# A change to a kernel

A Trainium2 kernel in Tile. Each change is traced through the code before it is run; then its result is given, and at the end why.

## The reference

~~~python
import jax, jax.numpy as jnp
from jax import lax
import numpy as np
D_MODEL = 2048
BATCH = 1
SEQ = 512
DEPTH = 2
PLE_DIM = 256
EPS = 1e-6
MIX = D_MODEL
CHUNK = 128
A_HEAD = 128
A_WIDTH = MIX // 4
A_HEADS = A_WIDTH // A_HEAD
B_GROUP = 128
B_WIDTH = MIX // 4
B_GROUPS = B_WIDTH // B_GROUP
CONV_W = 3
C_WIDTH = MIX - A_WIDTH - B_WIDTH
C_V = 128
C_HEADS = C_WIDTH // C_V
C_NOPE = 128
C_ROPE = 64
KV_RANK = 512
ROPE_BASE = 10000.0
Q_BLOCK = 128
IN_SPLITS = (A_WIDTH, A_WIDTH, A_WIDTH,
             B_WIDTH, B_WIDTH, B_WIDTH, B_WIDTH,
             C_HEADS * (C_NOPE + C_ROPE), KV_RANK, C_ROPE, C_WIDTH)
IN_WIDTH = 3 * A_WIDTH + 4 * B_WIDTH + C_HEADS * (C_NOPE + C_ROPE) + KV_RANK + C_ROPE + C_WIDTH
kernel_name = 'hybrid_sgu_shortconv_mla_encoder'
def rms_norm(x, g):
    x32 = x.astype(jnp.float32)
    y = x32 * lax.rsqrt(jnp.mean(x32 * x32, axis=-1, keepdims=True) + EPS)
    return y.astype(x.dtype) * g
def rope_tables(positions):
    inv = 1.0 / (ROPE_BASE ** (jnp.arange(0, C_ROPE, 2, dtype=jnp.float32) / C_ROPE))
    ang = positions.astype(jnp.float32)[..., None] * inv
    return jnp.cos(ang), jnp.sin(ang)
def apply_rope(x, cos, sin):
    half = x.shape[-1] // 2
    x1, x2 = x[..., :half], x[..., half:]
    out = jnp.concatenate([x1 * cos - x2 * sin, x2 * cos + x1 * sin], axis=-1)
    return out.astype(x.dtype)
def spatial_gating(u, v, z, v_gain, w_s, b_s):
    bsz, s_len, _ = u.shape
    v = rms_norm(v.reshape(bsz, s_len, A_HEADS, A_HEAD), v_gain)
    vc = v.reshape(bsz, s_len // CHUNK, CHUNK, A_HEADS, A_HEAD)
    s = jnp.einsum('hnm,bkmhc->bknhc', w_s, vc) + b_s.T[None, None, :, :, None]
    return u * s.reshape(bsz, s_len, A_WIDTH) * jax.nn.silu(z)
def short_conv(gate_b, gate_c, h, z, conv_w, conv_b):
    s_len = h.shape[1]
    pad = CONV_W // 2
    xp = jnp.pad(gate_c * h, ((0, 0), (pad, pad), (0, 0)))
    y = conv_b + sum(xp[:, j:j + s_len] * conv_w[j] for j in range(CONV_W))
    return gate_b * y * jax.nn.silu(z)
def latent_attention(q, c_kv, k_rope, z, cos, sin, kv_gain, w_ukv, qn_g, qr_g, kn_g, kr_g):
    bsz, s_len, _ = q.shape
    q = q.reshape(bsz, s_len, C_HEADS, C_NOPE + C_ROPE)
    q_nope = rms_norm(q[..., :C_NOPE], qn_g)
    q_rope = apply_rope(rms_norm(q[..., C_NOPE:], qr_g), cos[:, :, None], sin[:, :, None])
    kv = (rms_norm(c_kv, kv_gain) @ w_ukv).reshape(bsz, s_len, C_HEADS, C_NOPE + C_V)
    k_nope = rms_norm(kv[..., :C_NOPE], kn_g)
    v = kv[..., C_NOPE:]
    k_r = apply_rope(rms_norm(k_rope, kr_g), cos, sin)
    scale = (C_NOPE + C_ROPE) ** -0.5
    n_blk = s_len // Q_BLOCK
    def to_blocks(t):
        return jnp.moveaxis(t.reshape(bsz, n_blk, Q_BLOCK, *t.shape[2:]), 1, 0)
    def attend(blk):
        qn, qr = blk
        s = jnp.einsum('bqhd,bkhd->bhqk', qn, k_nope) + jnp.einsum('bqhr,bkr->bhqk', qr, k_r)
        w = jax.nn.softmax(s.astype(jnp.float32) * scale, axis=-1).astype(v.dtype)
        return jnp.einsum('bhqk,bkhd->bqhd', w, v)
    o = lax.map(attend, (to_blocks(q_nope), to_blocks(q_rope)))
    o = jnp.moveaxis(o, 0, 1).reshape(bsz, s_len, C_WIDTH)
    return o * jax.nn.silu(z)
def setup_inputs(seed: int = 0) -> dict:
    key = jax.random.key(seed)
    ks = jax.random.split(key, 24)
    f32 = jnp.float32
    def nrm(k, shape, scale):
        return jax.random.normal(k, shape, f32) * scale
    def gain(k, shape):
        return 1.0 + 0.01 * jax.random.normal(k, shape, f32)
    return {
        'x': jax.random.normal(ks[0], (BATCH, SEQ, D_MODEL), f32),
        'p': jax.random.normal(ks[1], (DEPTH, BATCH, SEQ, PLE_DIM), f32),
        'positions': jnp.broadcast_to(jnp.arange(SEQ, dtype=jnp.int32), (BATCH, SEQ)),
        'attn_norm': gain(ks[2], (DEPTH, D_MODEL)),
        'w_in': nrm(ks[3], (DEPTH, D_MODEL, IN_WIDTH), D_MODEL ** -0.5),
        'sgu_norm': gain(ks[4], (DEPTH, A_HEADS, A_HEAD)),
        'w_spatial': nrm(ks[5], (DEPTH, A_HEADS, CHUNK, CHUNK), CHUNK ** -0.5),
        'b_spatial': gain(ks[6], (DEPTH, A_HEADS, CHUNK)),
        'conv_w': nrm(ks[7], (DEPTH, CONV_W, B_WIDTH), CONV_W ** -0.5),
        'conv_b': nrm(ks[8], (DEPTH, B_WIDTH), 0.01),
        'kv_norm': gain(ks[9], (DEPTH, KV_RANK)),
        'w_ukv': nrm(ks[10], (DEPTH, KV_RANK, C_HEADS * (C_NOPE + C_V)), KV_RANK ** -0.5),
        'q_nope_norm': gain(ks[11], (DEPTH, C_NOPE)),
        'q_rope_norm': gain(ks[12], (DEPTH, C_ROPE)),
        'k_nope_norm': gain(ks[13], (DEPTH, C_NOPE)),
        'k_rope_norm': gain(ks[14], (DEPTH, C_ROPE)),
        'out_norm': gain(ks[15], (DEPTH, MIX)),
        'w_out': nrm(ks[16], (DEPTH, MIX, D_MODEL), MIX ** -0.5),
        'ple_norm': gain(ks[17], (DEPTH, D_MODEL)),
        'w_ple_gate': nrm(ks[18], (DEPTH, D_MODEL, D_MODEL), D_MODEL ** -0.5),
        'w_ple_proj': nrm(ks[19], (DEPTH, PLE_DIM, D_MODEL), PLE_DIM ** -0.5),
    }
def reference(x, p, positions, attn_norm, w_in, sgu_norm, w_spatial, b_spatial, conv_w, conv_b,
              kv_norm, w_ukv, q_nope_norm, q_rope_norm, k_nope_norm, k_rope_norm,
              out_norm, w_out, ple_norm, w_ple_gate, w_ple_proj):
    cos, sin = rope_tables(positions)
    split_pts = [int(c) for c in np.cumsum(IN_SPLITS)[:-1]]
    out_pts = [A_WIDTH, A_WIDTH + B_WIDTH]
    h = x
    for i in range(DEPTH):
        hn = rms_norm(h, attn_norm[i])
        proj = hn @ w_in[i]
        (a_u, a_v, a_z, b_b, b_c, b_h, b_z, c_q, c_kv, c_kr, c_z) = jnp.split(proj, split_pts, axis=-1)
        y_a = spatial_gating(a_u, a_v, a_z, sgu_norm[i], w_spatial[i], b_spatial[i])
        y_b = short_conv(b_b, b_c, b_h, b_z, conv_w[i], conv_b[i])
        y_c = latent_attention(c_q, c_kv, c_kr, c_z, cos, sin, kv_norm[i], w_ukv[i],
                               q_nope_norm[i], q_rope_norm[i], k_nope_norm[i], k_rope_norm[i])
        g_a, g_b, g_c = jnp.split(out_norm[i], out_pts)
        y = jnp.concatenate([rms_norm(y_a, g_a), rms_norm(y_b, g_b), rms_norm(y_c, g_c)], axis=-1)
        h = h + y @ w_out[i]
        gate = jax.nn.sigmoid(rms_norm(h, ple_norm[i]) @ w_ple_gate[i])
        h = h + gate * (p[i] @ w_ple_proj[i])
    return h
_drawn_inputs = setup_inputs
def setup_inputs(seed=0):
    import zlib
    import numpy as np
    out = dict(_drawn_inputs(seed))
    spreads = {}
    factors = {'attn_norm': 3.048,
     'sgu_norm': 23.067,
     'b_spatial': 23.205,
     'conv_b': 8.0,
     'kv_norm': 5.831,
     'q_nope_norm': 8.0,
     'q_rope_norm': 8.0,
     'k_nope_norm': 8.0,
     'k_rope_norm': 8.0,
     'out_norm': 5.685,
     'ple_norm': 64.0}
    for name, (base, spread) in spreads.items():
        noise = np.random.default_rng([zlib.crc32(name.encode()), seed]).standard_normal(out[name].shape)
        drawn = base * np.exp(spread * noise) if base else spread * noise
        out[name] = __import__('jax').numpy.asarray(drawn.astype(out[name].dtype))
    for name, factor in factors.items():
        out[name] = (out[name] * factor).astype(out[name].dtype)
    return out
~~~

## The kernel

This version passes the check below. Parts that the changes do not touch are left out, as marked.

~~~python
import math
from contextlib import ExitStack
import numpy as np
import concourse.bass as bass
import concourse.tile as tile
from concourse import mybir
from concourse.masks import make_identity
from concourse._compat import with_exitstack
F32 = mybir.dt.float32
F32R = mybir.dt.float32r
I32 = mybir.dt.int32
AF = mybir.ActivationFunctionType
ALU = mybir.AluOpType
AX = mybir.AxisListType
P = 128
S = 512
NT = S // P
D = 2048
KD = D // P
DEPTH = 2
HEADS = 8
NPAIR = HEADS // 2
NOPE, ROPE, VD = 128, 64, 128
HALF = ROPE // 2
RANK = 512
KR = RANK // P
KP = 2
EPS = 1e-6
SCALE = (NOPE + ROPE) ** -0.5
OFF_U, OFF_V, OFF_ZA = 0, 512, 1024
OFF_B, OFF_C, OFF_H, OFF_ZB = 1536, 2048, 2560, 3072
OFF_Q = 3584
OFF_KV = OFF_Q + HEADS * (NOPE + ROPE)
OFF_KR = OFF_KV + RANK
OFF_ZC = OFF_KR + ROPE
G512 = [OFF_ZA, OFF_U, OFF_ZB, OFF_C, OFF_H, OFF_B, OFF_ZC, OFF_ZC + 512]
I_ZA, I_U, I_ZB, I_C, I_H, I_B, I_ZC0, I_ZC1 = range(8)
FQ = 2 * (NOPE + ROPE)
FK = FQ + HALF
C_ATTN, C_PLE, C_OUT, C_KVN, C_QN, C_KN, C_CW, C_CB, C_BS = 0, 16, 32, 48, 52, 53, 54, 66, 70
NCOL = 74
R_SGU, R_QR, R_KR = 0, 512, 576
NROW = 640
INV_FREQ = [
# ... lines 45 to 49 left out
    0.003162277862429619, 0.0023713738191872835, 0.0017782794311642647, 0.0013335214462131262,
    0.0010000000474974513, 0.0007498941849917173, 0.000562341301701963, 0.00042169648804701865,
    0.0003162277862429619, 0.0002371373848291114, 0.00017782794020604342, 0.0001333521504420787,
]
TURNS = {2.0 ** 16: 0.37835047045272496, 2.0 ** 2: 0.6366197723675814}
NU = 60
ST, FN = (2, 2, 2, 1, 1), (1, 1, 0, 1, 0)
def _chunks(value, bits, n):
    out, rest = [], value
    for i in range(1, n + 1):
        step = 2.0 ** (-bits * i)
        c = math.floor(rest / step) * step
        out.append(c)
        rest -= c
    return out, rest
@with_exitstack
def trunk(ctx, tc, xT, pT, pos, freq, pars, rows, wsp, wckv, wv, w512, wq0, wq, wkv, wout, wgate, wple, outT):
    nc = tc.nc
    v, a, g, pe, sync = nc.vector, nc.scalar, nc.gpsimd, nc.tensor, nc.sync
    cst = ctx.enter_context(tc.tile_pool(name="cst", bufs=1))
    lay = ctx.enter_context(tc.tile_pool(name="lay", bufs=1))
    sml = ctx.enter_context(tc.tile_pool(name="sml", bufs=4))
    wst = ctx.enter_context(tc.tile_pool(name="wst", bufs=3))
    tmp = ctx.enter_context(tc.tile_pool(name="tmp", bufs=2))
    big = ctx.enter_context(tc.tile_pool(name="big", bufs=NU))
    psp = ctx.enter_context(tc.tile_pool(name="psp", bufs=8, space=bass.MemoryType.PSUM))
    drp = ctx.enter_context(tc.tile_pool(name="drp", bufs=1, space=bass.MemoryType.DRAM))
    cnt = [0]
    def nm(s):
        cnt[0] += 1
        return f"{s}{cnt[0]}"
    def U(s, dt=F32):
        return big.tile([P, S], dt, tag="u", name=nm(s))
    def T(s, tag, dt=F32):
        return tmp.tile([P, S], dt, tag=tag, name=nm(s), bufs=2)
    BANKS = {"mm": 2, "s": 3, "o": 1, "tr": 2}
    def bank(tag="tr"):
        return psp.tile([P, S], F32, tag=tag, name=nm(tag), bufs=BANKS[tag])
    def small(n, s="sm"):
        return sml.tile([P, n], F32, tag=f"{s}{n}", name=nm(s))
    W2, HS = 2 * S, S // 2
    ident = cst.tile([P, P], F32, name="ident")
    make_identity(nc, ident)
    ones = cst.tile([P, P], F32, name="ones")
    g.memset(ones, 1.0)
    mhalf = cst.tile([P, 32], F32, name="mhalf")
    g.memset(mhalf, -0.5)
    par = cst.tile([P, DEPTH * NCOL], F32, name="par")
    sync.dma_start(par, pars)
    warm = cst.tile([P, 1], F32, name="warm")
    a.activation(out=warm, in_=ones[:, 0:1], func=AF.Square)
    hdram = drp.tile([KD, P, S], F32, name="hdram")
    ydram = drp.tile([8, P, S], F32, name="ydram")
    mdram = drp.tile([KD, P, S], F32, name="mdram")
    def split(src, gain=None, hi=None, lo=None):
        if gain is None:
            a.copy(hi, src)
            v.tensor_tensor(out=lo, in0=src, in1=hi.bitcast(F32), op=ALU.subtract)
        else:
            a.activation(out=hi, in_=src, func=AF.Copy, scale=gain)
            v.scalar_tensor_tensor(out=lo, in0=src, scalar=gain, in1=hi.bitcast(F32),
                                   op0=ALU.mult, op1=ALU.subtract)
    def splitU(src, gain=None):
        hi, lo = U("hi", F32R), U("lo", F32R)
        split(src, gain, hi, lo)
        return hi, lo
    def wtile(s, tag, dt=F32):
        return wst.tile([P, W2], dt, tag=tag, name=nm(s), bufs={"R": 4, "raw": 4, "whi": 3, "wlo": 3}[tag])
    def parts(raw, n, tags=("whi", "wlo")):
        hi, lo = wtile("whi", tags[0], F32R), wtile("wlo", tags[1], F32R)
        split(raw[:, :n], None, hi[:, :n], lo[:, :n])
        return hi, lo
    def weight(load, n=2 * S, tags=("whi", "wlo")):
        raw = wtile("raw", "raw")
        load(raw)
        return parts(raw, n, tags)
    def kview(w, i, n, ft):
        return w.rearrange("p (f i c) -> p f i c", f=4, i=2)[:, :, i, :] if ft else w[:, i * n:(i + 1) * n]
    def like(ps, ft):
        return ps.rearrange("p (f c) -> p f c", f=4) if ft else ps
    def mm3(out, lh, ll, rh, rl, start, stop, **kw):
        pe.matmul(out, lh, rh, start=start, stop=False, **kw)
        pe.matmul(out, lh, rl, start=False, stop=False, **kw)
        pe.matmul(out, ll, rh, start=False, stop=stop, **kw)
    def ftload(w, u):
        return lambda raw: sync.dma_start(raw.rearrange("p (q c) -> p q c", q=2),
                                          w[2 * u:2 * u + 2].rearrange("q p c -> p q c"))
    class Stat:
        def __init__(self):
            self.acc = None
        def add(self, src):
            if self.acc is None:
                self.acc = tmp.tile([P, S], F32, tag="acc", name=nm("acc"), bufs=1)
                a.activation(out=self.acc, in_=src, func=AF.Square)
            else:
                sq = T("sq", "e2")
                a.activation(out=sq, in_=src, func=AF.Square)
                v.tensor_tensor(out=self.acc, in0=self.acc, in1=sq, op=ALU.add)
        def mean(self, n, eps=EPS):
            ps = bank()
            for t in range(NT):
                pe.matmul(ps[:, t:t + 1], self.acc[:, t * P:(t + 1) * P], ones[:, 0:1], start=True, stop=True)
            m = small(NT, "mean")
            v.tensor_scalar(out=m, in0=ps[:, 0:NT], scalar1=1.0 / n, scalar2=eps, op0=ALU.mult, op1=ALU.add)
            return m
    def rpow(m, n, out=None):
        r = small(n, "rs") if out is None else out
        g.tensor_tensor(out=r, in0=m, in1=mhalf[:, 0:n], op=ALU.pow)
        return r
    def rroot(m, n, count):
        g.tensor_scalar(out=m, in0=m, scalar1=1.0 / count, scalar2=EPS, op0=ALU.mult, op1=ALU.add)
        return rpow(m, n)
    def tokrow(r):
        d = T("diag", "e1")
        v.tensor_tensor(out=blocks(d), in0=ident.unsqueeze(1).to_broadcast([P, NT, P]),
                        in1=r.unsqueeze(2).to_broadcast([P, NT, P]), op=ALU.mult)
        ps = bank()
        pe.matmul(ps, ones, d, start=True, stop=True)
        rt = lay.tile([P, S], F32, tag="rT", name=nm("rT"), bufs=2)
        a.copy(rt, ps)
        return rt
    def blocks(t, n=4):
        return t.rearrange("p (b c) -> p b c", b=n)
    def scaled(x, r, n):
        x3 = blocks(x, n)
        v.tensor_tensor(out=x3, in0=x3, in1=r.unsqueeze(2).to_broadcast(list(x3.shape)), op=ALU.mult)
    def tables(res):
        W = NT * HALF
        pi = cst.tile([P, NT], I32, name="pi")
        g.dma_start(pi, pos)
        fr = cst.tile([P, HALF], F32, name="fr")
# ... lines 181 to 183 left out
        def w(s):
            return tmp.tile([P, W], F32, tag="rp", name=nm(s), bufs=4)
        def rnd(src, unit, s):
            m = 1.5 * 2.0 ** 23 * unit
            r = w(s)
            v.tensor_scalar(out=r, in0=src, scalar1=m, scalar2=None, op0=ALU.add)
            v.tensor_scalar(out=r, in0=r, scalar1=m, scalar2=None, op0=ALU.subtract)
            return r
# ... lines 192 to 228 left out
        sin = cst.tile([P, W], F32, name="sin")
# ... lines 230 to 233 left out
        cos = cst.tile([P, W], F32, name="cos")
        a.activation(out=cos, in_=ab, func=AF.Sin)
        res.extend((cos, sin))
    def rope_gains(row, cos, sin, scale, s):
        out = []
        for t, half in ((cos, 0), (sin, 1), (cos, 1), (sin, 0)):
            if isinstance(s, str):
                o = lay.tile([P, NT, HALF], F32, tag=f"{s}{len(out)}", name=nm(s))
# ... lines 242 to 249 left out
    def rope(x, tabs, nh, outs):
        c1, s2, c2, s1 = tabs
        def b(t):
            return t.unsqueeze(2).to_broadcast([P, NT, nh, HALF])
        x1, x2 = x[:, :, :, 0:HALF], x[:, :, :, HALF:ROPE]
        for lo, (xa, ta, xb, tb, op) in ((0, (x1, c1, x2, s2, ALU.subtract)), (HALF, (x2, c2, x1, s1, ALU.add))):
            m1 = tmp.tile([P, NT, nh, HALF], F32, tag="rp", name=nm("rp"), bufs=4)
            m2 = tmp.tile([P, NT, nh, HALF], F32, tag="rp", name=nm("rp"), bufs=4)
            v.tensor_tensor(out=m1, in0=xa, in1=b(ta), op=ALU.mult)
            v.tensor_tensor(out=m2, in0=xb, in1=b(tb), op=ALU.mult)
            for h in range(nh):
                v.tensor_tensor(out=outs[h][:, :, :, lo:lo + HALF],
                                in0=m1[:, :, h].unsqueeze(2).to_broadcast([P, NT, 2, HALF]),
                                in1=m2[:, :, h].unsqueeze(2).to_broadcast([P, NT, 2, HALF]), op=op)
    def transpose4(src):
        ps = bank()
        for t in range(NT):
            pe.transpose(ps[:, t * P:(t + 1) * P], src(t), ident)
        return ps
    col = lambda i, c: par[:, i * NCOL + c:i * NCOL + c + 1]
    class Operand:
        def __init__(self):
            self.x11, self.x21, self.x2, self.sa, self.sb = {}, {}, {}, {}, {}
        def put(self, k, src, gain):
            if k < KD // 2:
                for d, o in ((self.x11, 0), (self.x21, HS)):
                    t = U("xp", F32R)
                    split(src[:, o:o + HS], gain, t[:, 0:HS], t[:, HS:S])
                    d[k] = t
            else:
                self.x2[k - KD // 2] = splitU(src, gain)
        def plain(self, k, t):
            if k < KD // 2:
                x, o = (self.x11[k], t * P) if t < 2 else (self.x21[k], (t - 2) * P)
                return x[:, o:o + P], x[:, HS + o:HS + o + P]
            h, l = self.x2[k - KD // 2]
            return h[:, t * P:(t + 1) * P], l[:, t * P:(t + 1) * P]
        def combine(self, j, src, L):
            xa, xb = T("xa", "e1"), T("xb", "e5")
            for x, k in ((xa, j), (xb, j + KD // 2)):
                g.dma_start(x, src[k])
                a.activation(out=x, in_=x, func=AF.Copy, scale=col(L, C_ATTN + k))
            lo, up = slice(0, HS), slice(HS, S)
            v.tensor_tensor(out=xb[:, up], in0=xb[:, up], in1=xa[:, up], op=ALU.subtract)
            v.tensor_tensor(out=xa[:, up], in0=xa[:, lo], in1=xa[:, up], op=ALU.subtract)
            v.scalar_tensor_tensor(out=xa[:, lo], in0=xb[:, up], scalar=-1.0, in1=xa[:, lo],
                                   op0=ALU.mult, op1=ALU.subtract)
            v.scalar_tensor_tensor(out=xb[:, lo], in0=xa[:, lo], scalar=-1.0, in1=xb[:, lo],
                                   op0=ALU.mult, op1=ALU.subtract)
            self.sa[j], self.sb[j] = splitU(xa), splitU(xb)
        def get(self, name, k, t):
            o = t * P
            if name == "A11":
                x = self.x11[k]
                return x[:, o:o + P], x[:, HS + o:HS + o + P]
            d, off = {"A12": (self.x2, 0), "A22": (self.x2, HS), "S2": (self.sa, 0), "S3": (self.sa, HS),
                      "S4": (self.sb, 0), "S1": (self.sb, HS)}[name]
            h, l = d[k]
            return h[:, off + o:off + o + P], l[:, off + o:off + o + P]
    st = Stat()
    X = Operand()
    def load0(k):
        t = T("x", "e7")
        a.dma_start(t, xT[k])
        X.put(k, t, col(0, C_ATTN + k))
        st.add(t)
    trig = []
    for L in range(DEPTH):
        C = lambda c: col(L, c)
        row = lay.tile([P, NROW - R_QR], F32, tag="row", name=nm("row"))
        g.dma_start(row, rows[L, R_QR:].partition_broadcast(P))
        src = xT if L == 0 else hdram
        def ft(gi):
            def load(kk, raw):
                o = slice(kk % 2 * HS, (kk % 2 + 1) * HS)
                sync.dma_start(raw.rearrange("p (f c) -> p f c", f=4),
                               w512[L, gi, :, kk // 2, :, o].rearrange("f p c -> p f c"))
            return load, True
        def rowsof(*pieces):
            n = sum(p[2] for p in pieces)
            def load(kk, raw):
                d = raw[:, :2 * n].rearrange("p (i c) -> p i c", i=2)
                at = 0
                for w, o, c in pieces:
                    sync.dma_start(d[:, :, at:at + c], w[2 * kk:2 * kk + 2, :, o:o + c].rearrange("i p c -> p i c"))
                    at += c
            return load, False
        def spill(s):
            return drp.tile([NT, P, S], F32, name=nm(s))
        def fetch(dst, sp, c):
            g.dma_start(dst.rearrange("p (t c) -> p t c", t=NT), sp[:, :, c].rearrange("t p c -> p t c"))
        pb = {("c", t): bank(tg) for t, tg in zip(range(NT), ("mm", "mm", "tr", "tr"))}
        pb.update({("h", t): bank(tg) for t, tg in zip(range(NT), ("s", "s", "s", "o"))})
        blk = {"c": I_C, "h": I_H}
        def first(b):
            raw = wtile("raw", "raw")
            hi, lo = wtile("whi", "whi", F32R), wtile("wlo", "wlo", F32R)
            for i in range(2):
                sync.dma_start(kview(raw, i, S, True),
                               w512[L, blk[b], :, 0, :, i * P:(i + 1) * P].rearrange("f p c -> p f c"))
                split(*(kview(x, i, S, True) for x in (raw,)), None, kview(hi, i, S, True), kview(lo, i, S, True))
            return hi, lo
# ... lines 352 to 371 left out
        rN = lay.tile([P, NT], F32, tag="rN", name=nm("rN"))
        rpow(st.mean(D), NT, rN)
        rM = lay.tile([P, NT], F32, tag="rM", name=nm("rM"))
# ... lines 375 to 382 left out
        SLOTS = [("mm", "mm"), ("s", "s"), ("s", "o")]
        turn = [0]
        def pair(b0, b1, n, out, step):
# ... lines 386 to 389 left out
            def product(bk, name, w, kk, first=False):
                wh, wl = w
                for i in range(2):
                    for t in range(2):
                        ah, al = X.get(name, 2 * kk + i, t)
                        mm3(like(bk[t][:, :n], ftl), ah, al, kview(wh, i, n, ftl), kview(wl, i, n, ftl),
                            first and kk + i == 0, kk == KK - 1 and i == 1, skip_group_check=True)
                step()
            def pr(raw):
                return parts(raw, n2)
            def load(ld, kk, tag="raw"):
                raw = wtile("raw", tag)
                ld(kk, raw)
                return raw
            def add(x, y):
                v.tensor_tensor(out=x[:, :n2], in0=x[:, :n2], in1=y[:, :n2], op=ALU.add)
            def copied(bk, tag, r, o):
                cp = [T("ev", tag)[:, :n] for _ in range(2)]
                for t in range(2):
                    a.activation(out=cp[t], in_=bk[t][:, :n], func=AF.Copy, scale=r[:, o + t:o + t + 1])
                return cp
            def plus(cp, bk, r, o):
                for t in range(2):
                    v.scalar_tensor_tensor(out=cp[t], in0=bk[t][:, :n], scalar=r[:, o + t:o + t + 1], in1=cp[t],
                                           op0=ALU.mult, op1=ALU.add)
            bx = [bank(t) for t in tx]
            R = []
# ... lines 417 to 462 left out
            for t in range(2):
                out(0, 2 + t, c7[t])
        tasks = []
        def step(n=1):
            while tasks and n:
                try:
                    next(tasks[0])
                    n -= 1
                except StopIteration:
                    tasks.pop(0)
        def to(*sps):
            def out(j, t, x):
                sp, n = sps[j]
                g.dma_start(sp[t][:, :n], x[:, :n])
            return out
        def combos(ks):
            for k in ks:
                X.combine(k, src, L)
                yield
        bd, zbd, ud, zad, vd, ckd = (spill(s) for s in ("bd", "zbd", "ud", "zad", "vd", "ckd"))
        qd = [spill("qd") for _ in range(NPAIR)]
        zcd = [spill("zcd") for _ in range(2)]
        rows_ab = {}
        ycd = drp.tile([4, P, S], F32, name=nm("ycd"))
        cols = [slice(f * P, (f + 1) * P) for f in range(4)]
        def get(s, sp, f):
            x = U(s)
            fetch(x, sp, cols[f])
            return x
        def task_conv():
            x = get("ch", chd, 0)
            yield
            yield
            yield
            for f in range(4):
                w = lambda j: C(C_CW + 4 * j + f)
                ps = transpose4(lambda t: x[:, t * P:(t + 1) * P])
                y = U("yc")
                a.activation(out=y, in_=ps, func=AF.Identity, scale=w(1), bias=C(C_CB + f))
                yield
                v.scalar_tensor_tensor(out=y[:, 1:S], in0=ps[:, 0:S - 1], scalar=w(0), in1=y[:, 1:S],
                                       op0=ALU.mult, op1=ALU.add)
                if f < 3:
                    x = get("ch", chd, f + 1)
                yield
                v.scalar_tensor_tensor(out=y[:, 0:S - 1], in0=ps[:, 1:S], scalar=w(2), in1=y[:, 0:S - 1],
                                       op0=ALU.mult, op1=ALU.add)
                g.dma_start(ycd[f], y)
                yield
                yield
        def task_b():
            st_b = Stat()
            b, z = get("b", bd, 0), get("zb", zbd, 0)
            yield
            yield
            yield
            for f in range(4):
                a.activation(out=z, in_=z, func=AF.Silu)
                y = U("yb")
                g.dma_start(y, ycd[f])
                yield
                v.tensor_tensor(out=b, in0=b, in1=z, op=ALU.mult)
                if f < 3:
                    z = get("zb", zbd, f + 1)
                yield
                yield
                ps = transpose4(lambda t: b[:, t * P:(t + 1) * P])
                v.tensor_tensor(out=y, in0=y, in1=ps, op=ALU.mult)
                g.dma_start(ydram[4 + f], y)
                if f < 3:
                    b = get("b", bd, f + 1)
                yield
                st_b.add(y)
                yield
                yield
            rows_ab[4] = tokrow(rpow(st_b.mean(512), NT))
        def task_a():
            ss = small(2 * NT, "ssa")
            for half in range(2):
                for hp in range(2):
                    c = slice(hp * HS, (hp + 1) * HS)
                    def get(s, sp):
                        x = U(s)
                        g.dma_start(x.rearrange("p (t c) -> p t c", t=2),
                                    sp[2 * half:2 * half + 2, :, c].rearrange("t p c -> p t c"))
                        return x
                    y, z, vl = get("u", ud), get("za", zad), get("vn", vd)
                    yield
                    yield
                    yield
                    a.activation(out=z, in_=z, func=AF.Silu)
                    yield
                    v.tensor_tensor(out=y, in0=y, in1=z, op=ALU.mult)
                    vh = U("vh", F32R)
                    a.copy(vh, vl)
                    yield
                    v.tensor_tensor(out=vl.bitcast(F32R), in0=vl, in1=vh.bitcast(F32), op=ALU.subtract)
                    wsh, wsl = weight(lambda raw: sync.dma_start(raw[:, 0:HS], wsp[L][:, c]), HS)
                    four = lambda x: x.rearrange("p (t h c) -> p t h c", t=2, h=2)
                    yield
                    ps = bank()
                    for h in range(2):
                        m = slice(h * P, (h + 1) * P)
                        mm3(ps[:, h * HS:(h + 1) * HS].rearrange("p (t c) -> p t c", t=2), wsh[:, m], wsl[:, m],
                            four(vh)[:, :, h, :], four(vl.bitcast(F32R))[:, :, h, :], True, True)
                    for h in range(2):
                        yh = four(y)[:, :, h, :]
                        v.scalar_tensor_tensor(out=yh, in0=ps[:, h * HS:(h + 1) * HS].rearrange("p (t c) -> p t c", t=2),
                                               scalar=C(C_BS + 2 * hp + h), in1=yh, op0=ALU.add, op1=ALU.mult)
                    yield
                    for t in range(2):
                        i = (2 * half + t) * 2 + hp
                        a.activation(out=ps[:, t * HS:(t + 1) * HS], in_=y[:, t * HS:(t + 1) * HS], func=AF.Square,
                                     accum_out=ss[:, i:i + 1])
                    yield
                    ps = bank()
                    for h in range(2):
                        for t in range(2):
                            o = (2 * h + t) * P
                            pe.transpose(ps[:, o:o + P], four(y)[:, t, h, :], ident)
                    x = U("ya")
                    a.copy(x, ps)
                    g.dma_start(ydram[2 * hp:2 * hp + 2, :, half * HS:(half + 1) * HS].rearrange("h p s -> p h s"),
                                x.rearrange("p (h s) -> p h s", h=2))
                    yield
            m = small(NT, "mean")
            s2 = ss.rearrange("p (t h) -> p t h", h=2)
            v.tensor_tensor(out=m, in0=s2[:, :, 0], in1=s2[:, :, 1], op=ALU.add)
            rows_ab[0] = tokrow(rroot(m, NT, 512))
# ... lines 592 to 614 left out
        qtab, ktab = [], []
        def task_kr():
            xk, sq = U("xk")[:, 0:NT * ROPE], U("sq")
            for i in range(2):
                g.dma_start(blocks(xk)[:, :, i * HALF:(i + 1) * HALF], qd[i][:, :, FQ:FK].rearrange("t p c -> p t c"))
            qtab.extend(rope_gains(row[:, 0:ROPE], *trig, SCALE, "qt"))
            yield
            kt = U("kt")
            ktab.extend(rope_gains(row[:, R_KR - R_QR:], *trig, 1.0, kt))
            yield
            yield
            a.activation(out=sq[:, 0:NT * ROPE], in_=xk, func=AF.Square)
            m = small(4, "ms")
            v.tensor_reduce(out=m, in_=blocks(sq[:, 0:NT * ROPE]), axis=AX.X, op=ALU.add)
            r = rroot(m, NT, ROPE)
            yield
            scaled(xk, r, NT)
            d = sq.rearrange("p (t d c) -> p t d c", t=NT, d=2)
            rope(xk.rearrange("p (t h c) -> p t h c", t=NT, h=1), ktab, 1, [d])
            yield
            ps = transpose4(lambda t: d[:, t].rearrange("p d c -> p (d c)"))
            krh, krl = U("krh", F32R), U("krl", F32R)
            a.copy(krh, ps)
            v.tensor_tensor(out=krl[0:ROPE], in0=ps[0:ROPE], in1=krh[0:ROPE].bitcast(F32), op=ALU.subtract)
            g.memset(krl[ROPE:P].bitcast(F32), 0.0)
            keys.extend((krh, krl))
        def task_ck():
            for f in range(KR):
                x = T("ck", "e7")
                fetch(x, ckd, slice(f * P, (f + 1) * P))
                for _ in range(8 if f == 0 else 2):
                    yield
                ps = transpose4(lambda t: x[:, t * P:(t + 1) * P])
                ck.append(splitU(ps, C(C_KVN + f)))
        ys = [None] * KD
        def task_y():
            order = (4, 5, 6, 7, 0, 1, 2, 3)
            got = {}
            def get(i):
                if i < len(order):
                    got[i] = U("y")
                    g.dma_start(got[i], ydram[order[i]])
            get(0)
            get(1)
            yield
            for i, k in enumerate(order):
                y = got.pop(i)
                get(i + 2)
                yield
                v.tensor_tensor(out=y, in0=y, in1=rows_ab[k // 4 * 4], op=ALU.mult)
                ys[k] = splitU(y, C(C_OUT + k))
                yield
        def drain():
            while tasks:
                step()
        tasks.extend((combos((6, 7)), task_conv()))
        pair(ft(I_B), ft(I_ZB), 512, to((bd, 512), (zbd, 512)), step)
        drain()
        tasks.append(task_b())
        pair(ft(I_U), ft(I_ZA), 512, to((ud, 512), (zad, 512)), step)
        if L == 0:
            tasks.append(tables(trig))
        pair(rowsof((wv[L], 0, 512)), rowsof((wckv[L], 0, 512)), 512, out_v, step)
        drain()
        tasks.extend((task_a(), task_kr()))
        pair(rowsof((wq0[L], 0, FK)), rowsof((wq[L, 0], 0, FQ), (wq0[L], FK, HALF)), FK,
             to((qd[0], FK), (qd[1], FK)), step)
        pair(rowsof((wq[L, 1], 0, FQ)), rowsof((wq[L, 2], 0, FQ)), FQ, to((qd[2], FQ), (qd[3], FQ)), step)
        drain()
        def out_z(j, t, x):
            a.activation(out=x, in_=x, func=AF.Silu)
            g.dma_start(zcd[j][t], x)
        done = [0]
        def step6():
            done[0] += 1
            step(1 if done[0] <= 16 else 2)
        tasks.extend((task_ck(), task_y()))
        pair(ft(I_ZC0), ft(I_ZC1), 512, out_z, step6)
        drain()
        krh, krl = keys
# ... lines 695 to 698 left out
        def kv(h, tag="mm"):
            kn = U("kn")
            kvh, kvl = U("kvh", F32R), U("kvl", F32R)
            n = NOPE + VD
            wh, wl = weight(lambda r: sync.dma_start(r.rearrange("p (k c) -> p k c", k=2),
                                                     wkv[L, h].rearrange("k p c -> p k c")), tags=("R", "R"))
            for b in range(2):
                pb = bank(tag)
                for t in (2 * b, 2 * b + 1):
                    o = slice(t * P, (t + 1) * P)
                    ps = pb[:, t % 2 * n:(t % 2 + 1) * n]
                    for k in range(KR):
                        c = slice(k * n, (k + 1) * n)
                        mm3(ps, ck[k][0][:, o], ck[k][1][:, o], wh[:, c], wl[:, c], k == 0, k == KR - 1)
                o = slice(b * HS, (b + 1) * HS)
                two = lambda x: x.rearrange("p (t c) -> p t c", t=2)
                pn, pv = two(pb)[:, :, 0:NOPE], two(pb)[:, :, NOPE:n]
                sq = T("sq", "e5")[:, 0:HS]
                a.activation(out=two(sq), in_=pn, func=AF.Square)
                m = small(2, "ms")
                v.tensor_reduce(out=m, in_=two(sq), axis=AX.X, op=ALU.add)
                r = rroot(m, 2, NOPE)
                split(pv, None, two(kvh[:, o]), two(kvl[:, o]))
                v.tensor_tensor(out=two(kn[:, o]), in0=pn, in1=r.unsqueeze(2).to_broadcast([P, 2, NOPE]), op=ALU.mult)
                yield
            raw[h] = kn, kvh, kvl
        def kside(h):
            kn, kvh, kvl = raw.pop(h)
            ps = transpose4(lambda t: kn[:, t * P:(t + 1) * P])
            side[h] = [splitU(ps, C(C_KN)), kvh, kvl]
        def qload(h):
            p, o = h // 2, h % 2
            q, sq = U("qn"), U("sq")
            fetch(q, qd[p], slice(o * P, (o + 1) * P))
            a.activation(out=sq, in_=q, func=AF.Square)
            m = small(4, "ms")
            v.tensor_reduce(out=m, in_=blocks(sq), axis=AX.X, op=ALU.add)
            scaled(q, rroot(m, NT, P), NT)
            if o == 0:
                x = U("qr")
                fetch(x, qd[p], slice(2 * P, 3 * P))
                a.activation(out=sq, in_=x, func=AF.Square)
                m = small(8, "ms")
                v.tensor_reduce(out=m, in_=blocks(sq, 8), axis=AX.X, op=ALU.add)
                scaled(x, rroot(m, 8, ROPE), 8)
                qr[0] = x
            d = sq.rearrange("p (t d c) -> p t d c", t=NT, d=2)
            x = qr[0].rearrange("p (t h c) -> p t h c", t=NT, h=2)[:, :, o:o + 1]
            rope(x, qtab, 1, [d])
            qs[h] = q, d
            z = U("zc")
            fetch(z, zcd[h // 4], slice(h % 4 * P, (h % 4 + 1) * P))
            sz[h] = z
        def qside(h):
            q, d = qs.pop(h)
            ps = transpose4(lambda t: q[:, t * P:(t + 1) * P])
            qt = splitU(ps, qgain)
            ps = transpose4(lambda t: d[:, t].rearrange("p d c -> p (d c)"))
            q2 = U("q2", F32R)
            a.copy(q2, ps)
            v.tensor_tensor(out=q2[ROPE:P], in0=ps[ROPE:P], in1=q2[ROPE:P].bitcast(F32), op=ALU.subtract)
            side[h] += [qt, q2]
        def zside(h, half):
            z = sz[h][:, half * HS:(half + 1) * HS]
            scaled(z, rcs[h][:, 2 * half:2 * half + 2], 2)
            ps = bank()[:, 0:HS]
            for i in range(2):
                pe.transpose(ps[:, i * P:(i + 1) * P], z[:, i * P:(i + 1) * P], ident)
            a.copy(z, ps)
            return z
        st_c = Stat()
        def scores(h, half):
            (kh, kl), _, _, (qh, ql), q2 = side[h]
            pn = []
            if half == 0:
                rcs[h] = small(NT, "rc")
            for t in (2 * half, 2 * half + 1):
                o = slice(t * P, (t + 1) * P)
                ps = bank("s")
                pe.matmul(ps, qh[:, o], kh, start=True, stop=False)
                pe.matmul(ps, qh[:, o], kl, start=False, stop=False)
                pe.matmul(ps, ql[:, o], kh, start=False, stop=False)
                pe.matmul(ps, q2[:, o], krh, start=False, stop=False)
                pe.matmul(ps, q2[:, o], krl, start=False, stop=True)
                mx = small(1, "mx")
                v.tensor_reduce(out=mx, in_=ps, axis=AX.X, op=ALU.max, negate=True)
                e = U("e")
                sm = small(1, "sm")
                a.activation(out=e, in_=ps, func=AF.Exp, bias=mx, accum_out=sm)
                v.reciprocal(rcs[h][:, t:t + 1], sm)
                pn.append(e)
            return pn
        def weightsT(pn):
            out = []
            for jj in range(2):
                ps = bank()
                for j in range(2):
                    c = slice((2 * jj + j) * P, (2 * jj + j + 1) * P)
                    for i in range(2):
                        pe.transpose(ps[:, j * HS + i * P:j * HS + (i + 1) * P], pn[i][:, c], ident)
                out.append(splitU(ps))
            return out
        ybuf = [None]
        def values(h, half, pt2):
            _, vhh, vll, _, _ = side[h]
            if half == 0:
                ybuf[0] = U("yc")
            y = ybuf[0][:, half * HS:(half + 1) * HS]
            z = zside(h, half)
            po = bank("o")[:, 0:HS]
            for k in range(NT):
                ph, pl = pt2[k // 2]
                c, o = slice(k * P, (k + 1) * P), slice(k % 2 * HS, (k % 2 + 1) * HS)
                mm3(po, vhh[:, c], vll[:, c], ph[:, o], pl[:, o], k == 0, k == NT - 1)
            v.tensor_tensor(out=y, in0=po, in1=z, op=ALU.mult)
            if half:
                ys[8 + h] = splitU(ybuf[0], C(C_OUT + 8 + h))
                st_c.add(ybuf[0])
        def wout_part(f, half, ps, q, w):
            wh, wl = w
            for i in range(4):
                c = slice((4 * q + i) * P, (4 * q + i + 1) * P)
                k = 8 * half + 4 * q + i
                mm3(ps, wh[:, c], wl[:, c], ys[k][0], ys[k][1], k % 8 == 0, k % 8 == 7)
        def fillers():
            for f in range(KD):
                ps = bank("mm")
                w = weight(ftload(wout[L, f], 0))
                for q in range(2):
                    wout_part(f, 0, ps, q, w)
                    if q == 1:
                        t = T("old", "e7")
                        g.dma_start(t, src[f])
                        v.tensor_tensor(out=t, in0=ps, in1=t, op=ALU.add)
                        sync.dma_start(mdram[f], t)
                    yield
        fl = fillers()
        def F(n=1):
            for _ in range(n):
                next(fl, None)
# ... lines 839 to 850 left out
        next(gen2)
        F(ST[3])
        next(gen2, None)
        gen = kv(2)
        pn = scores(0, 0)
        qload(1)
        F(ST[4])
        fl_n = FN
        for h in range(HEADS):
            more = h + 1 < HEADS
            p0 = weightsT(pn)
            pn = scores(h, 1)
            next(gen, None)
            F(fl_n[0])
            values(h, 0, p0)
            if more:
                kside(h + 1)
            F(fl_n[1])
            if more:
                qside(h + 1)
            next(gen, None)
            F(fl_n[2])
            p1 = weightsT(pn)
            if more:
                pn = scores(h + 1, 0)
            next(gen, None)
            if h + 2 < HEADS:
                qload(h + 2)
            gen = kv(h + 3) if h + 3 < HEADS else iter(())
            F(fl_n[3])
            values(h, 1, p1)
            side.pop(h)
            sz.pop(h)
            F(fl_n[4])
        F(64)
        st_p = Stat()
        hs, xs = [], []
        pt = []
        for k in range(KP):
# ... lines 890 to 892 left out
            split(t, None, w[:, 0:S], w[:, S:W2])
            pt.append((w[:, 0:S], w[:, S:W2]))
        TAGS = ("mm", "s", "mm", "s", "s", "o")
        rC = [None]
        def ev_out(k, ps):
            t = T("mid", "e7")
            g.dma_start(t, mdram[k])
            if rC[0] is None:
                rC[0] = tokrow(rpow(st_c.mean(2 * 512), NT))
            hn = U("h")
            v.tensor_tensor(out=hn, in0=ps, in1=rC[0], op=ALU.mult)
            v.tensor_tensor(out=hn, in0=hn, in1=t, op=ALU.add)
            hs.append(hn)
            xs.append(splitU(hn, C(C_PLE + k)))
            st_p.add(hn)
        def groups(part, evac):
            for fs in [(0, 1, 2)] + [(f,) for f in range(3, KD)]:
                pss = {f: bank(TAGS[f % len(TAGS)]) for f in fs}
                ws = {}
                for u in range(2):
                    for f in fs:
                        part(f, u, pss[f], ws)
                        if u:
                            evac(f, pss[f])
        def out_part(f, u, ps, ws):
            if u == 0:
                ws[f] = weight(ftload(wout[L, f], 1))
            wout_part(f, 1, ps, u, ws[f])
# ... lines 921 to 923 left out
        X = Operand()
# ... lines 925 to 947 left out
        def gate_part(f, u, ps, ws):
            wh, wl = weight(ftload(wgate[L, f], u))
            for i in range(8):
                c = slice(i * P, (i + 1) * P)
                k = 8 * u + i
                mm3(ps, wh[:, c], wl[:, c], xs[k][0], xs[k][1], k == 0, k == KD - 1)
        groups(gate_part, ev_gate)
def _ftiles(w):
    k, n = w.shape
    return np.ascontiguousarray(w.reshape(k // 512, 4, P, n // P, P).transpose(3, 0, 2, 1, 4)).reshape(n // P, k // 512, P, 512)
def _layout(x, p, positions, attn_norm, w_in, sgu_norm, w_spatial, b_spatial, conv_w, conv_b,
            kv_norm, w_ukv, q_nope_norm, q_rope_norm, k_nope_norm, k_rope_norm,
            out_norm, w_out, ple_norm, w_ple_gate, w_ple_proj):
    A = {}
# ... lines 962 to 975 left out
    hq = NOPE + ROPE
    def pair(i, q):
        o = OFF_Q + 2 * q * hq
        w = w_in[i]
        parts = [w[:, o:o + NOPE], w[:, o + hq:o + hq + NOPE], w[:, o + NOPE:o + hq], w[:, o + hq + NOPE:o + 2 * hq]]
        if q == 0:
            parts.append(w[:, OFF_KR:OFF_KR + ROPE])
        return np.concatenate(parts, 1).reshape(KD, P, -1)
# ... lines 984 to 992 left out
def kernel(**inputs):
# ... lines 994 to 998 left out
    for name, t in arrays.items():
        t = np.ascontiguousarray(t)
        feed[f"in_{name}_dram"] = t
        args.append(nc.dram_tensor(f"in_{name}_dram", t.shape, mybir.dt.from_np(t.dtype), kind="ExternalInput").ap())
    args.append(nc.dram_tensor("out_0_dram", (KD, P, S), F32, kind="ExternalOutput").ap())
# ... lines 1004 to 1008 left out
~~~

## The check

Each version is built for the chip and then run in the instruction-level simulator with its race detector on. The run must end, and the outputs must be finite and agree with the reference within bounds. A version can fail by a data race, a semaphore race, a deadlock, NaN or inf, wrong values, a read of memory that it has not written, or a refusal by the build. The simulator fills memory that was never written with NaN and refuses most reads of bytes that still belong to an earlier tile. Tile gives a tile its slot at its first write; tiles of one tag take their slots in the order in which the code first writes them, while other ready work may be reordered; a deadlock over slots is found when the kernel is built.

## Change 1, to the kernel above

~~~diff
--- before.py
+++ after.py
@@ -53,7 +53,7 @@
 ]
 TURNS = {2.0 ** 16: 0.37835047045272496, 2.0 ** 2: 0.6366197723675814}
 NU = 60
-ST, FN = (2, 2, 2, 1, 1), (1, 1, 0, 1, 0)
+ST, FN = (1, 2, 2, 1, 1), (1, 1, 0, 1, 0)
 def _chunks(value, bits, n):
     out, rest = [], value
     for i in range(1, n + 1):
@@ -137,12 +137,12 @@
     class Stat:
         def __init__(self):
             self.acc = None
-        def add(self, src):
+        def add(self, src, sq=None):
             if self.acc is None:
                 self.acc = tmp.tile([P, S], F32, tag="acc", name=nm("acc"), bufs=1)
                 a.activation(out=self.acc, in_=src, func=AF.Square)
             else:
-                sq = T("sq", "e2")
+                sq = T("sq", "e2") if sq is None else sq
                 a.activation(out=sq, in_=src, func=AF.Square)
                 v.tensor_tensor(out=self.acc, in0=self.acc, in1=sq, op=ALU.add)
         def mean(self, n, eps=EPS):
@@ -475,11 +475,21 @@
                 sp, n = sps[j]
                 g.dma_start(sp[t][:, :n], x[:, :n])
             return out
+        def gated(sp):
+            held = {}
+            def out(j, t, x):
+                if j:
+                    a.activation(out=x, in_=x, func=AF.Silu)
+                    held[t] = x
+                else:
+                    v.tensor_tensor(out=x, in0=x, in1=held.pop(t), op=ALU.mult)
+                    g.dma_start(sp[t], x)
+            return out
         def combos(ks):
             for k in ks:
                 X.combine(k, src, L)
                 yield
-        bd, zbd, ud, zad, vd, ckd = (spill(s) for s in ("bd", "zbd", "ud", "zad", "vd", "ckd"))
+        bd, ud, vd, ckd = (spill(s) for s in ("bd", "ud", "vd", "ckd"))
         qd = [spill("qd") for _ in range(NPAIR)]
         zcd = [spill("zcd") for _ in range(2)]
         rows_ab = {}
@@ -512,54 +522,55 @@
                 yield
         def task_b():
             st_b = Stat()
-            b, z = get("b", bd, 0), get("zb", zbd, 0)
-            yield
-            yield
-            yield
+            got = {}
+            def ask(f):
+                if f < 4:
+                    y = U("yb")
+                    g.dma_start(y, ycd[f])
+                    got[f] = get("b", bd, f), y
+            ask(0)
+            ask(1)
+            for _ in range(5):
+                yield
             for f in range(4):
-                a.activation(out=z, in_=z, func=AF.Silu)
-                y = U("yb")
-                g.dma_start(y, ycd[f])
-                yield
-                v.tensor_tensor(out=b, in0=b, in1=z, op=ALU.mult)
-                if f < 3:
-                    z = get("zb", zbd, f + 1)
-                yield
-                yield
+                b, y = got.pop(f)
                 ps = transpose4(lambda t: b[:, t * P:(t + 1) * P])
                 v.tensor_tensor(out=y, in0=y, in1=ps, op=ALU.mult)
+                yield
                 g.dma_start(ydram[4 + f], y)
-                if f < 3:
-                    b = get("b", bd, f + 1)
-                yield
-                st_b.add(y)
+                st_b.add(y, ps)
+                yield
+                ask(f + 2)
+                yield
                 yield
                 yield
             rows_ab[4] = tokrow(rpow(st_b.mean(512), NT))
         def task_a():
             ss = small(2 * NT, "ssa")
+            got = {}
+            def ask(i):
+                def get(s, sp):
+                    x = U(s)
+                    half, c = i // 2, slice(i % 2 * HS, (i % 2 + 1) * HS)
+                    g.dma_start(x.rearrange("p (t c) -> p t c", t=2),
+                                sp[2 * half:2 * half + 2, :, c].rearrange("t p c -> p t c"))
+                    return x
+                if i < 4:
+                    got[i] = get("u", ud), get("vn", vd)
+            ask(0)
+            for _ in range(5):
+                yield
             for half in range(2):
                 for hp in range(2):
                     c = slice(hp * HS, (hp + 1) * HS)
-                    def get(s, sp):
-                        x = U(s)
-                        g.dma_start(x.rearrange("p (t c) -> p t c", t=2),
-                                    sp[2 * half:2 * half + 2, :, c].rearrange("t p c -> p t c"))
-                        return x
-                    y, z, vl = get("u", ud), get("za", zad), get("vn", vd)
-                    yield
-                    yield
-                    yield
-                    a.activation(out=z, in_=z, func=AF.Silu)
-                    yield
-                    v.tensor_tensor(out=y, in0=y, in1=z, op=ALU.mult)
+                    y, vl = got.pop(2 * half + hp)
                     vh = U("vh", F32R)
                     a.copy(vh, vl)
                     yield
                     v.tensor_tensor(out=vl.bitcast(F32R), in0=vl, in1=vh.bitcast(F32), op=ALU.subtract)
                     wsh, wsl = weight(lambda raw: sync.dma_start(raw[:, 0:HS], wsp[L][:, c]), HS)
+                    yield
                     four = lambda x: x.rearrange("p (t h c) -> p t h c", t=2, h=2)
-                    yield
                     ps = bank()
                     for h in range(2):
                         m = slice(h * P, (h + 1) * P)
@@ -570,6 +581,7 @@
                         v.scalar_tensor_tensor(out=yh, in0=ps[:, h * HS:(h + 1) * HS].rearrange("p (t c) -> p t c", t=2),
                                                scalar=C(C_BS + 2 * hp + h), in1=yh, op0=ALU.add, op1=ALU.mult)
                     yield
+                    ask(2 * half + hp + 1)
                     for t in range(2):
                         i = (2 * half + t) * 2 + hp
                         a.activation(out=ps[:, t * HS:(t + 1) * HS], in_=y[:, t * HS:(t + 1) * HS], func=AF.Square,
@@ -668,10 +680,10 @@
             while tasks:
                 step()
         tasks.extend((combos((6, 7)), task_conv()))
-        pair(ft(I_B), ft(I_ZB), 512, to((bd, 512), (zbd, 512)), step)
+        pair(ft(I_B), ft(I_ZB), 512, gated(bd), step)
         drain()
         tasks.append(task_b())
-        pair(ft(I_U), ft(I_ZA), 512, to((ud, 512), (zad, 512)), step)
+        pair(ft(I_U), ft(I_ZA), 512, gated(ud), step)
         if L == 0:
             tasks.append(tables(trig))
         pair(rowsof((wv[L], 0, 512)), rowsof((wckv[L], 0, 512)), 512, out_v, step)
@@ -761,11 +773,12 @@
         def zside(h, half):
             z = sz[h][:, half * HS:(half + 1) * HS]
             scaled(z, rcs[h][:, 2 * half:2 * half + 2], 2)
-            ps = bank()[:, 0:HS]
+            pb = bank("o")
             for i in range(2):
-                pe.transpose(ps[:, i * P:(i + 1) * P], z[:, i * P:(i + 1) * P], ident)
-            a.copy(z, ps)
-            return z
+                o = HS + i * P
+                pe.transpose(pb[:, o:o + P], z[:, i * P:(i + 1) * P], ident)
+            a.copy(z, pb[:, HS:S])
+            return z, pb[:, 0:HS]
         st_c = Stat()
         def scores(h, half):
             (kh, kl), _, _, (qh, ql), q2 = side[h]
@@ -799,13 +812,11 @@
                 out.append(splitU(ps))
             return out
         ybuf = [None]
-        def values(h, half, pt2):
+        def values(h, half, pt2, z, po):
             _, vhh, vll, _, _ = side[h]
             if half == 0:
                 ybuf[0] = U("yc")
             y = ybuf[0][:, half * HS:(half + 1) * HS]
-            z = zside(h, half)
-            po = bank("o")[:, 0:HS]
             for k in range(NT):
                 ph, pl = pt2[k // 2]
                 c, o = slice(k * P, (k + 1) * P), slice(k % 2 * HS, (k % 2 + 1) * HS)
@@ -861,8 +872,9 @@
             p0 = weightsT(pn)
             pn = scores(h, 1)
             next(gen, None)
+            zo = zside(h, 0)
             F(fl_n[0])
-            values(h, 0, p0)
+            values(h, 0, p0, *zo)
             if more:
                 kside(h + 1)
             F(fl_n[1])
@@ -877,8 +889,9 @@
             if h + 2 < HEADS:
                 qload(h + 2)
             gen = kv(h + 3) if h + 3 < HEADS else iter(())
+            zo = zside(h, 1)
             F(fl_n[3])
-            values(h, 1, p1)
+            values(h, 1, p1, *zo)
             side.pop(h)
             sz.pop(h)
             F(fl_n[4])
~~~

### Trace

1. Hunks, in order.
- `ST` becomes `(1, 2, 2, 1, 1)`: filler count before head 0 falls from 8 to 7. Tag "mm" and `whi`/`wlo` are touched.
- `Stat.add` takes an optional `sq`.
- `gated(sp)` is new: Silu on j=1 tiles, held in a dict, then multiplied into j=0 tiles and stored.
- Spills `zbd` and `zad` disappear.
- `task_b`: prefetch of `b` and `y` two deep, no `z`, square written into the `tr` bank.
- `task_a`: prefetch of `u` and `vn`, no `z`.
- Two `pair` calls use `gated`.
- `zside` takes bank "o": transposes in columns 256–511, `po` in 0–255.
- `values` receives `z, po`. Two `zside` calls sit before `F`.

2. `ST`. Each next of `fillers` issues one half of an f, leaving `ps = bank("mm")` open across the yield after q=0. Does the odd count run the generator short? The loop makes 3 calls per head, so 7+24=31 yields. There are 16×2=32, and `F(64)` issues the rest, including `sync.dma_start(mdram[f], t)`, before `groups` reads `mdram`. All 16 rows are written.

3. Does an open filler bank jam "mm" with its two slots? `kv` opens one `pb` per b, and its last readers (`split(pv...)`, `tensor_tensor(out=two(kn...))`) are issued before the yield. One filler bank plus one kv bank is two. Head 0 now goes: kv b0 with the filler open, F closes it, F opens the next, kv b1, then F closes it. Head 1 starts even: kv b0, F opens, F closes, kv b1, F opens. Never more than one kv bank is needed while a filler is open. Lines 839 to 850 of the warm-up are left out. What is visible there still advances a `kv` generator between F calls, with the same one-bank use. The held `whi`/`wlo` of a filler meet no rival, since `kv` asks for `tags=("R", "R")`.

4. `gated`: meaning first. The reference has `gate_b * y * silu(z)` and `u * s * silu(z)`. The old code multiplied `b` by Silu of z after reload, and the new code does so before the spill, elementwise in the same token layout. The two operands share t and the 512 columns of their blocks (`I_B` with `I_ZB`, `I_U` with `I_ZA`), since `to` stored j=0 into `bd` and j=1 into `zbd` at the same t. The product is the same.

5. Is Silu in place on `x` safe? The pair might still need that tile. `out_z` does exactly `a.activation(out=x, in_=x, func=AF.Silu)` for both j through the same `pair`, so the handed tile is final. The operands of the multiply are two SBUF fp32 tiles, legal for VectorE. The width is n=512, equal to `sp[t]`.

6. Does j=1 come before j=0 for each t? For t of 2 and 3, the printed tail `out(0, 2 + t, c7[t])` is the last call, so the j=1 call for those rows has gone before. For t of 0 and 1 the deciding lines 417 to 462 are left out. A wrong order would raise a KeyError at `held.pop(t)`.

7. Held tiles also live longer. `copied` takes `T("ev", tag)`, two slots per tag. If the pair rewrote that tag before the j=0 call, the slot could not be released. The tag choice is in the same left-out lines. Among the tasks, `task_b` no longer takes `e2` for its squares. `combos` takes `e1` and `e5` only in the first two steps of the `I_B` pair, and `tokrow` takes `e1` at the end. A task tile waiting for a held slot waits for a multiply that does not read that task's result, so no printed cycle follows.

8. `task_b` slots in "u". Count for X: `x11` 8, `x2` 16, `sa` 16, `sb` 16 make 56. `x21` is absent from `get`, so the pairs do not read it through that method. With `NU = 60`, four slots remain. `ask(0)` and `ask(1)` take y0, b0, y1, b1, which is four. Trip f=0: b0 is last read by `transpose4`, y0 by the store and `st_b.add`, all issued before `ask(2)`. So two slots become free, and y2, b2 bring it to four. f=1 likewise gives `ask(3)`; f=2 and f=3 ask nothing. Four fits exactly, and `task_conv` has been drained earlier.

9. `st_b.add(y, ps)`: at f=0 `acc` is None, so `ps` is ignored and `acc` is written by Square. At f=1 ACT writes the whole `ps` in fp32, after `v.tensor_tensor(out=y, in0=y, in1=ps)` has read it, and the add reads one PSUM input and one SBUF input. The Trainium skill's PSUM page allows ScalarE 4-byte writes and forbids two engines in one bank at once. Tile orders same-bank accesses of one tensor, so the read, the write and the second read are serialized. `ps` is fully written by four transposes and then by the Square.

10. Who writes `bd` before `task_b`? The `I_B` pair with `gated(bd)`, all four t, followed by `drain()`. `ycd[f]` is written by `task_conv` before the same drain. For `task_a`, `ud` comes from the second pair and `vd` from `out_v`, left out but unchanged in use. No read of `zbd` or `zad` remains in the printed lines.

11. `task_a` slots. `ask(0)` takes y, vl; vh is the third. `ask(1)` comes after both `mm3` groups, the last readers of vl and vh, so those can be freed: y, u', vn', then `ya` make four. Trip 1: y is freed by the transposes, so u', vn', ya, vh' are four. After its matmuls vl' and vh' go, and so on. `ask(4)` does nothing. Peak four again, and `task_kr` begins only after the generator ends.

12. `ask` indices: i=1 gives half 0, columns 256–511; i=2 gives half 1, columns 0–255. `got.pop(2 * half + hp)` and `c` agree with that. `ask` sits between matmul and Square and touches neither `y` nor `ps`.

13. `zside` on bank "o", one slot. Order for h=0: transposes into 256–511, ACT copy into z, filler on "mm", `mm3` chain into 0–255, multiply. Next "o" tile: `zside(0, 1)`, issued after `values(0, 0)`, the last user of the former. No second "o" tile is opened between in the loop, so no slot cycle. Head 7 follows the same order.

14. Does `start=True` at k=0 harm the transposed half? The skill's PSUM page states that the flag clears written-bits of the whole 2 KiB bank × quadrants, not data. The copy of `pb[:, HS:S]` is issued earlier, and the same-bank tracker makes the PE write follow that ACT read. Afterwards only 0–255 is read. The transposes are each complete before the chain opens, and nothing else writes the bank until k=3 ends. The sums are intact.

15. Are the inputs of the earlier `zside` ready? `rcs[h][:, 0:2]` is from `scores(h, 0)`, issued in the previous head (for head 0, before the loop), and `[:, 2:4]` from `scores(h, 1)`, issued before. `sz[h]` is from `qload(h)`; `qload(h + 2)` writes another key, and `sz.pop(h)` follows `values(h, 1)`. `scaled`, the transposes and the copy touch each z half once.

16. Weighing. No printed line shows a fault. Pass is forecast. The riskiest new access is the read of `held.pop(t)`. Rows 2 and 3 are closed by `out(0, 2 + t, c7[t])`, while rows 0 and 1 and the slot lifetime rest on left-out lines. An order fault there would be a build error, a lifetime fault a slot deadlock. The tight U count of four comes next, and it closes by the release order in steps 8 and 11.

Verdict before the run: it passes the check (chance of passing: 77 in 100).

### Result

The version produced NaN or inf.

~~~text
NonfiniteError: qd172_891 has 16384 nan elements, 100%
~~~

## Trying a fix

The message reports a tensor named for `spill("qd")`, all NaN over 16384 elements. That is 4 × 128 × 32, the shape of `qd[i][:, :, FQ:FK]` read by `task_kr`. The read waits only for stores already issued. `task_kr` is queued behind `task_a` before the pair that stores `qd[0]` and `qd[1]`. Old `task_a` yielded 9 times in each of 4 trips, 36. The change makes it 5 + 4·5 = 25, so `task_kr` starts at step 26. A pair likely steps 28 times, seven products of four `kk`, and the loop calling `product` is left out. Step 36 lay in the next pair, step 26 lies before the stores of `qd[0]`. The shorter yield sequence in `task_a` set it off. The repair must place the read after both stores. Queuing `task_kr` after that `pair` does so whatever the yield counts; extra yields would only restore a coincidence. The other printed tasks read spills of pairs already issued.

~~~diff
--- before.py
+++ after.py
@@ -689,7 +689,8 @@
         pair(rowsof((wv[L], 0, 512)), rowsof((wckv[L], 0, 512)), 512, out_v, step)
         drain()
-        tasks.extend((task_a(), task_kr()))
+        tasks.append(task_a())
         pair(rowsof((wq0[L], 0, FK)), rowsof((wq[L, 0], 0, FQ), (wq0[L], FK, HALF)), FK,
              to((qd[0], FK), (qd[1], FK)), step)
+        tasks.append(task_kr())
         pair(rowsof((wq[L, 1], 0, FQ)), rowsof((wq[L, 2], 0, FQ)), FQ, to((qd[2], FQ), (qd[3], FQ)), step)
         drain()
~~~

Both stores now precede the first instruction of `task_kr`, so its loads depend on them. It still follows `task_a`, and the later `drain()` finishes it before `keys` is read. Its "u" demand is unchanged: `xk`, `sq`, `kt`, `krh` fill the four free slots, and `krl` takes the one that `xk` leaves. The build already accepted the other slot orders. A numerical fault hidden behind this one, in `gated` or `zside`, is the remaining risk and looks small. Chance of passing: 88 in 100.

The patched version passed the check.

The run confirms that reading `qd` after the call that stores it clears the NaN, and no second fault showed; the patched version was not run on a chip. It cures the fault and keeps `gated`, the shorter tasks and the new `zside`. `task_kr` is no longer entered during the first q pair. The 28 steps remain a guess at left-out lines. The old start of `task_kr` was step 37, not the step 36 that the try compares: the step after 36 yields enters it.

## Why change 1 failed

The rule, from the code: a spill must be written earlier in issue order than it is read. What protected these lines before was pacing alone: by the likely count of 28 steps a pair, step 37 fell inside the second q pair. At step 26 `tasks.pop(0)` runs and the same `step` enters `task_kr`. Tile keeps a traced read ahead of a later write, so a chip would load stale DRAM and form wrong rotary keys.

The trace in hindsight. Step 11 wrote "`task_kr` begins only after the generator ends" and used it only to protect the slot count. It never counted the yields of `task_a`, so it left open whether that end still fell after the first q pair. Step 10 asked who writes `bd`, `ud` and `vd` before their readers, but no step asked it of `qd`, whose reader's position moved although its lines did not change.

Step 16's "No printed line shows a fault" was too strong, for the printed code was enough to raise this one. `tasks.extend((task_a(), task_kr()))` stands before the pair that fills `qd[0]` and `qd[1]`, and `step` falls through `StopIteration` into the next task. Eight `k` in twos make four `product` calls for each of the seven names in `get`, which gives the likely 28.

Step 16 named `held.pop(t)` as the riskiest access. The message reports no fault there, and the patched version keeps `gated` and passes. The recounts in steps 2 and 8 (31 filler calls, 56 operand tiles) hold.

To carry over. When a change removes yields from a generator that paces work between matmul products, recount its yields against the steps of each `pair`, and check that every task queued behind it still issues its reads of a spill after the stores that write it.
